# A change to a kernel

A Trainium2 kernel in Tile. Each change is traced through the code before it is run; then its result is given, and at the end why.

## The inputs

From the reference program:

~~~python
D_MODEL = 1024
BATCH = 1
SEQ = 256
DEPTH = 2
DEC_BATCH = 8
DEC_SEQ = 8
PAST_LEN = 2048
PAGE_SIZE = 128
MIX = D_MODEL
G_A = MIX // 4
G_B = MIX // 4
G_C = MIX // 4
G_D = MIX // 4
N_MIXERS = 4
HEAD_DIM = 64
A_HEADS = G_A // HEAD_DIM
CHUNK = 128
POOL_WINDOWS = (2, 4, 8, 16)
POOL_GROUPS = len(POOL_WINDOWS)
POOL_GDIM = G_B // POOL_GROUPS
POOL_BUF = max(POOL_WINDOWS) - 1
SCONV_W = 3
DCONV_W = 31
D_FF = 128 * ((8 * D_MODEL // 3 + 127) // 128)
N_ADA = 9
ALPHA = (2 * DEPTH) ** 0.25
BETA = (8 * DEPTH) ** -0.25
SPLIT_SIZES = (G_A, G_A, G_B, G_C, G_C, G_C, G_D, G_D)
IN_COLS = sum(SPLIT_SIZES)
SPLIT_POINTS = tuple(int(s) for s in np.cumsum(SPLIT_SIZES)[:-1])
kernel_name = "hymba_style_conv_pool_sgu_decoder_step"
_first_inputs = setup_inputs
_narrow_inputs = setup_inputs
~~~

The reference program's inputs, by name, type and shape:

~~~text
x_prompt: float32 [1, 256, 1024]
x_sample: float32 [8, 8, 1024]
state_pool: float32 [2, 8, 15, 256]
state_sconv: float32 [2, 8, 2, 256]
state_dconv: float32 [2, 8, 30, 256]
c_prompt: float32 [1, 1024]
c_sample: float32 [8, 1024]
ln_in_g: float32 [1024]
ln_in_b: float32 [1024]
w_ada: float32 [2, 1024, 9216]
b_ada: float32 [2, 9216]
ffn1_w_gate: float32 [2, 1024, 2816]
ffn1_w_up: float32 [2, 1024, 2816]
ffn1_w_down: float32 [2, 2816, 1024]
w_in: float32 [2, 1024, 2048]
sgu_ln_g: float32 [2, 256]
sgu_ln_b: float32 [2, 256]
sgu_w: float32 [2, 4, 128, 128]
sgu_b: float32 [2, 4, 128]
pool_w: float32 [2, 4, 64, 64]
pool_scale: float32 [2, 256]
sconv_w: float32 [2, 3, 256]
dconv_w: float32 [2, 31, 256]
dconv_b: float32 [2, 256]
conv_ln_g: float32 [2, 256]
conv_ln_b: float32 [2, 256]
out_norm_g: float32 [2, 1024]
w_out: float32 [2, 1024, 1024]
ffn2_w_gate: float32 [2, 1024, 2816]
ffn2_w_up: float32 [2, 1024, 2816]
ffn2_w_down: float32 [2, 2816, 1024]
post_ln_g: float32 [2, 3, 1024]
post_ln_b: float32 [2, 3, 1024]
~~~

## The kernel

This version passes the check below. Parts that the changes do not touch are left out, as marked.

~~~python
import numpy as np
import concourse.bass as bass
import concourse.tile as tile
from concourse import mybir
F32 = mybir.dt.float32
F32R = mybir.dt.float32r
AF = mybir.ActivationFunctionType
ALU = mybir.AluOpType
PSUM = bass.MemoryType.PSUM
P = 128
DM = 1024
NK = DM // P
L = 2
DFF = 2816
NF = DFF // P
NP_ = 256
NB = 8
NT_S = 8
NS = NB * NT_S
N = NP_ + NS
ALPHA = float((2 * L) ** 0.25)
EPS = 1e-5
EPS_RMS = 1e-6
POOL_BUF = 15
WIN = (2, 4, 8, 16)
TOKB = ((0, 128), (128, 256), (192, 320))
UP = 44
DN = 22
U_FFN1 = 0
U_DN1 = UP
U_IN = UP + DN
U_OUT = U_IN + 16
U_FFN2 = U_OUT + 8
U_DN2 = U_FFN2 + UP
U_LAYER = U_DN2 + DN
# ... lines 36 to 43 stand in the diff
        nonlocal n
        cols[name] = (n, n + w)
        n += w
    add("ln_in_g", 8)
    add("ln_in_b", 8)
    for l in range(L):
        for i in range(3):
            add(f"pg{l}{i}", 8)
            add(f"pb{l}{i}", 8)
# ... lines 53 to 62 left out
PC, PN = _pcols()
PLN = PC["b_ada0"][0]
PCHALF = PC["b_ada1"][0]
def ada_parts():
    order = [(0, 0, 0, 4), (0, 1, 0, 4), (0, 0, 4, 4), (0, 1, 4, 4)]
# ... lines 68 to 72 left out
    return order
ADA = ada_parts()
ADA_PIECES = []
for _i, _p in enumerate(ADA):
    _n = _p[3] // 2
    ADA_PIECES += [(_i, _j, _n) for _j in range(_n)]
def ada_schedule():
    at = {0: 4, 2: 4}
    def spread(lo, hi, n):
        for i in range(n):
# ... lines 83 to 99 stand in the diff
    return (2, 2, 4, 6)[u] if u < 4 else u + LOOKAHEAD + 1
class Stream:
    def __init__(self, kk):
        self.kk = kk
        self.total = L * U_LAYER
        self.at = ada_schedule()
        items, nsplit, na = [], 0, 0
        for u in range(self.total):
            for _ in range(self.at.get(u, 0)):
                items.append(("a", na))
                na += 1
            while nsplit < min(ahead(u), self.total):
                if nsplit % 2 == 0:
                    items.append(("w", nsplit // 2))
                nsplit += 1
        self.items = items
        self.index = {it: i for i, it in enumerate(items)}
        self.left = [2 if it[0] == "w" else 1 for it in items]
        self.tiles = {}
        self.issued = 0
        self.u = -1
        self.pos = 8
# ... lines 122 to 132 stand in the diff
            i = self.issued
            if i >= RAW_BUFS and self.left[i - RAW_BUFS] > 0:
                break
            kind, n = self.items[i]
            t = kk.raw.tile([P, 2048], F32, tag="raw", name=f"raw{i}")
            src = kk.io["w_main"][n] if kind == "w" else kk.io["w_ada"][n]
            kk.nc.sync.dma_start(t, src)
# ... lines 140 to 149 left out
    def split_hi(self, n):
        kk, out = self.kk, []
        while self.nsplit < min(n, self.total):
            s = self.nsplit
            it = ("w", s // 2)
            if self.index[it] not in self.tiles:
                break
            raw = self.get(it)[:, (s % 2) * 1024:(s % 2) * 1024 + 1024]
            hi = kk.sp.tile([P, 1024], F32R, tag="whi", name=f"whi{s}")
            lo = kk.sp.tile([P, 1024], F32R, tag="wlo", name=f"wlo{s}")
            kk.nc.scalar.copy(hi, raw)
            self.units[s] = (hi, lo)
            out.append((it, raw, hi, lo))
            self.nsplit += 1
        return out
    def split_lo(self, todo):
        for it, raw, hi, lo in todo:
            self.kk.nc.vector.tensor_tensor(lo, raw, hi, op=ALU.subtract)
            self.done(it)
    def split_until(self, n):
        while self.nsplit < min(n, self.total):
            todo = self.split_hi(self.nsplit + 1)
            assert todo
            self.split_lo(todo)
    def open_budget(self, u=None):
        self.budget += self.at.pop(self.u + 1 if u is None else u, 0)
    def ada(self, n):
        for _ in range(min(n, self.budget)):
            self.kk.ada_mm(self.ada_next)
            self.ada_next += 1
# ... lines 180 to 205 stand in the diff
            self.next_unit()
        assert self.pos + n <= 8
        hi, lo = self.cur
        a, b = self.pos * P, (self.pos + n) * P
        self.pos += n
        return hi[:, a:b], lo[:, a:b]
def sam(ap):
    return ap.rearrange("p (b t) -> p b t", t=NT_S)
class Kern:
# ... lines 215 to 217 left out
        self.io = io
        self.raw, self.sp, self.c, self.t, self.ps = pools
        self.pend = []
        self.st = Stream(self)
    def T(self, name, dt=F32):
        return self.big.tile([P, N], dt, tag="h", name=name)
    def mm(self, name, w=N):
        return self.ps.tile([P, w], F32, tag="mm", bufs=6, name=name)
    def rn(self, name):
        return self.ps.tile([P, 332], F32, tag="rn", bufs=2, name=name)
# ... lines 228 to 230 left out
    def cbc(self, ap, n):
        return ap.unsqueeze(2).to_broadcast(list(ap.shape) + [n])
    def setup(self):
        nc, io = self.nc, self.io
# ... lines 235 to 240 left out
        self.par = c.tile([P, PN], F32, name="par")
# ... lines 242 to 252 left out
        self.o256 = c.tile([P, P], F32, name="o256")
        nc.vector.memset(self.o256, 1.0 / 256)
        self.mhalf = c.tile([P, 3], F32, name="mhalf")
# ... lines 256 to 261 left out
        mv = c.tile([P, 3, 2], F32, name="mvx")
# ... lines 263 to 279 left out
        zs = []
# ... lines 281 to 285 left out
            z = c.tile([P, N], F32, tag="res", bufs=8, name=f"x{k}")
# ... lines 287 to 296 left out
        pm = self.rn("bmean")
# ... lines 298 to 305 left out
        nc.vector.tensor_tensor(w, w, self.cbc(m, 8), op=ALU.subtract)
    def layer_consts(self, l):
        nc, io, c = self.nc, self.io, self.c
        self.wsT = c.tile([P, 4, P], F32, tag="wsT", name=f"wsT{l}")
        nc.sync.dma_start(self.wsT, io["wsT"][:, l])
        self.wsS = c.tile([P, 4, 64], F32, tag="wsS", name=f"wsS{l}")
        nc.sync.dma_start(self.wsS, io["wsS"][:, l])
        self.pw = c.tile([P, 2, P], F32, tag="pw", name=f"pw{l}")
        nc.sync.dma_start(self.pw, io["pw"][:, l])
        self.sgln = c.tile([P, 2, 256], F32, tag="sgln", name=f"sgln{l}")
        nc.sync.dma_start(self.sgln, io["sgln"][:, l])
        self.sgb = c.tile([P, 2, P], F32, tag="sgb", name=f"sgb{l}")
# ... lines 318 to 321 left out
        nc.gpsimd.affine_select(self.wsT, self.wsT, pattern=[[0, 4], [1, P]], compare_op=ALU.is_ge,
                                fill=0.0, base=0, channel_multiplier=-1)
        nc.gpsimd.affine_select(self.wsS, self.wsS, pattern=[[0, 4], [8, 8], [1, 8]], compare_op=ALU.is_ge,
                                fill=0.0, base=64, channel_multiplier=-1)
# ... lines 326 to 333 left out
        ps = self.ada_ps
# ... lines 335 to 366 left out
    def modpars(self, l, i, gname, bname, ks):
        nc = self.nc
        k0, k1 = ks
        n = k1 - k0
        ada = self.ada_sb[l]
        if k0 == 0:
            self.A = self.t.tile([P, NK, 9], F32, tag="modA", bufs=2, name=f"A{l}{i}")
            self.B = self.t.tile([P, NK, 9], F32, tag="modB", bufs=2, name=f"B{l}{i}")
# ... lines 375 to 382 left out
    def gate(self, l, i, half):
        src = self.ada_sb[l][:, (3 * i + 2) * 8:(3 * i + 3) * 8, :]
        if not half:
            return src
        G = self.t.tile([P, NK, 9], F32, tag="G", bufs=1, name=f"G{l}{i}")
        self.nc.vector.tensor_scalar(G, src, 0.5, None, op0=ALU.mult)
        return G
    def stat(self, S, col, srcs, w):
        n = len(srcs)
        for j, (a, b) in enumerate(TOKB):
            for i, src in enumerate(srcs):
# ... lines 394 to 399 stand in the diff
        q = self.t.tile([P, N], F32, tag="sq", bufs=2, name="sq" + nm)
        self.nc.scalar.activation(q, src, AF.Square)
        return q
    def acc_add(self, m, d):
        nc = self.nc
        if m == 0:
# ... lines 406 to 416 stand in the diff
        self.stat(S, 3, [self.accQ], self.k1024)
        self.lv = self.t.tile([P, 12], F32, tag="lnv", bufs=2, name="v" + nm)
# ... lines 419 to 429 stand in the diff
        V(v[:, 6:9], v[:, 0:3], v[:, 0:3], op=ALU.mult)
        V(v[:, 3:6], v[:, 3:6], v[:, 6:9], op=ALU.subtract)
        self.stat(Q7, 0, [q7], self.k1024)
        V(v[:, 3:6], Q7, v[:, 3:6], op=ALU.add)
# ... lines 434 to 446 stand in the diff
            self.nc.tensor.matmul(ps[:, o:o + b - a], r[:, j:j + 1].to_broadcast([P, P]), self.ident[:, a:b],
                                  start=True, stop=True)
    def z_begin(self, zs, rb, nb, nm):
        self.zs, self.rb_, self.nb_, self.zn = zs, rb, nb, nm
        self.xhi, self.xlo = [], []
    def z_pair(self, k0, lead=False):
        nc = self.nc
        ks = (k0, k0 + 1)
        V = nc.vector.tensor_tensor
        xs, his, los = {}, {}, []
        groups = [(k0,), (k0 + 1,)] if lead else [ks]
        for k in ks:
            xs[k] = self.c.tile([P, N], F32, tag="xf", bufs=3, name=f"xf{self.zn}{k}")
            his[k] = self.c.tile([P, N], F32R, tag="xhi", bufs=8, name=f"xhi{self.zn}{k}")
        for grp in groups:
            if self.rb_ is not None:
                for k in grp:
                    V(self.zs[k], self.zs[k], self.rb_, op=ALU.mult)
                for k in grp:
                    V(self.zs[k], self.zs[k], self.nb_, op=ALU.add)
            for k in grp:
# ... lines 468 to 478 stand in the diff
            self.xlo.append(lo)
            los.append((lo, xs[k], his[k]))
        return los
    def z_lo(self, los):
        for lo, x, hi in los:
            self.nc.vector.tensor_tensor(lo, x, hi, op=ALU.subtract)
    def residual(self, gname, bname):
        for k in range(NK):
            z = self.zs[k]
            g0, b0 = PC[gname][0] + k, PC[bname][0] + k
            self.st.abg.append(lambda z=z, g0=g0, b0=b0: self.nc.scalar.activation(
                z, z, AF.Identity, scale=self.apar[:, g0:g0 + 1], bias=self.apar[:, b0:b0 + 1]))
        return self.zs
    def acc3(self, ps, w, x, first, last):
        (hi, lo), (xh, xl) = w, x
        mm = self.nc.tensor.matmul
        mm(ps, hi, xh, start=first, stop=False)
        mm(ps, hi, xl, start=False, stop=False)
        mm(ps, lo, xh, start=False, stop=last)
    def kouter(self, x, banks, first, last):
        mm = self.nc.tensor.matmul
        ws = [self.st.tile() for _ in banks]
        xh, xl = x
        for w, b in zip(ws, banks):
            mm(b, w[0], xh, start=first, stop=False)
            mm(b, w[1], xh, start=False, stop=False)
        for w, b in zip(ws, banks):
# ... lines 506 to 516 stand in the diff
                los = self.z_pair(k + 2)
# ... lines 518 to 526 stand in the diff
        banks = [self.mm(f"zc{nm}{i}") for i in range(4)]
        def params(k):
            if k:
                st.open_budget(2)
            st.ada(4)
            self.ada_adv(3)
            self.modpars(0, 0, gb[0], gb[1], (k, k + 4))
        params(0)
        los = self.z_pair(0, lead=True)
        st.split_until(2)
# ... lines 537 to 549 left out
    def proj(self, p):
        for k in range(NK):
            self.acc3(p, self.st.tile(), self.xk(k), k == 0, k == NK - 1)
        return p
    def ffn(self, nm, G, gb, mid, late, first):
        nc, st = self.nc, self.st
        hs = []
        with self.tc.tile_pool(name="h" + nm, bufs=2 * NF) as self.big:
            return self.ffn_body(nm, G, gb, mid, late, first, hs)
    def ffn_body(self, nm, G, gb, mid, late, first, hs):
        nc, st = self.nc, self.st
        def glu(m, pg, pu):
            sg = self.t.tile([P, N], F32, tag="sg", bufs=2, name=f"sg{nm}{m}")
# ... lines 563 to 576 left out
        xs = self.residual(*gb)
        for m in range(2, NF):
# ... lines 579 to 582 left out
            glu(m, pg, self.proj(self.mm(f"u{nm}{m}")))
        mid()
        self.acc_init(nm)
        for m in range(NK):
            po = self.mm(f"o{nm}{m}")
            if m == 1:
                self.ada_adv(3)
                Gt = G()
                self.evac(p0, Gt, xs[0], 0)
                self.acc_add(0, xs[0])
# ... lines 593 to 599 stand in the diff
                continue
            self.evac(po, Gt, xs[m], m)
            if m < NK - 1:
                self.acc_add(m, xs[m])
# ... lines 604 to 645 stand in the diff
    def mix_body(self, l, gb, G, late):
        nc, st, io, tp, mp = self.nc, self.st, self.io, self.t, self.mp
        nm = f"m{l}"
        par = self.par
        outs = []
        V = nc.vector
        def Y(name):
            return mp.tile([P, N], F32, tag="y", bufs=8, name=name)
        eD, cD, eB, eBs, eC, eCs = [], [], [], [], [], []
        for j in range(2):
            a = mp.tile([P, 286], F32, name=f"eD{l}{j}")
            b = mp.tile([P, 40, 38], F32, tag="cD", bufs=2, name=f"cD{l}{j}")
            nc.gpsimd.memset(a[:, 0:30], 0.0)
            nc.gpsimd.dma_start(b[:, 32:40, 0:30], io["pre_d"][:, l, j])
            eD.append(a)
            cD.append(b)
        for j in range(2):
            for lst, lss, w, nme in ((eB, eBs, 15, "b"), (eC, eCs, 2, "c")):
                a = mp.tile([P, w + NP_], F32, name=f"e{nme}{l}{j}")
                b = mp.tile([P, NB, w + 8], F32, name=f"es{nme}{l}{j}")
                nc.gpsimd.memset(a[:, 0:w], 0.0)
# ... lines 667 to 673 stand in the diff
        aD = [mp.tile([P, N], F32, name=f"aD{l}{j}") for j in range(2)]
        sgs = []
        for j in range(2):
            sg = tp.tile([P, N], F32, tag="sg", bufs=2, name=f"sgm{l}{j}")
            nc.scalar.activation(sg, gg[j], AF.Sigmoid)
            sgs.append(sg)
# ... lines 680 to 707 stand in the diff
            pl.append(o)
            sp = [mp.tile([P, 271], F32, tag="sp", bufs=2, name=f"s{i}p{l}{j}") for i in range(2)]
            ss = [mp.tile([P, NB, 23], F32, tag="ss", bufs=2, name=f"s{i}s{l}{j}") for i in range(2)]
            cp, cs_, sh = e, es, 1
            for g in range(2 * j + 2):
                np_, nss = sp[g % 2], ss[g % 2]
                lo = sh * 2 - 1
                p0 = 0 if g < 2 * j + 1 else 64
                V.tensor_tensor(np_[p0:P, lo:271], cp[p0:P, lo:271], cp[p0:P, lo - sh:271 - sh], op=ALU.add)
                V.tensor_tensor(nss[p0:P, :, lo:23], cs_[p0:P, :, lo:23], cs_[p0:P, :, lo - sh:23 - sh], op=ALU.add)
                if g // 2 == j:
                    q = slice(64 * (g % 2), 64 * (g % 2) + 64)
                    V.tensor_tensor(o[q, 0:16], np_[q, 15:31], self.inv[q, j, 0:16], op=ALU.mult)
                    V.scalar_tensor_tensor(o[q, 16:NP_], np_[q, 31:271], self.inv[q, j, 16:17], e[q, 31:271],
                                           op0=ALU.mult, op1=ALU.subtract)
                    V.scalar_tensor_tensor(sam(o[q, NP_:N]), nss[q, :, 15:23], self.inv[q, j, 16:17],
                                           es[q, :, 15:23], op0=ALU.mult, op1=ALU.subtract)
# ... lines 725 to 886 stand in the diff
        gname, bname = "ln_in_g", "ln_in_b"
        for l in range(L):
            def late(l=l, i=1):
                self.ada_adv(3)
                if i < 3:
                    self.modpars(l, i, f"pg{l}{i - 1}", f"pb{l}{i - 1}", (0, NK))
                elif l + 1 < L:
                    self.modpars(l + 1, 0, f"pg{l}2", f"pb{l}2", (0, NK))
            if l == 0:
                self.z_begin(xs, None, None, "f0")
            else:
                self.z_begin(xs, *self.ln_finish(xs[NK - 1]), f"f{l}")
            xs = self.ffn(f"f{l}", lambda: self.gate(l, 0, True), (gname, bname),
# ... lines 900 to 902 left out
            xs = self.mixers(l, (gname, bname), lambda: self.gate(l, 1, False), lambda: late(i=2))
            gname, bname = f"pg{l}1", f"pb{l}1"
            self.z_begin(xs, *self.ln_finish(xs[NK - 1]), f"h{l}")
            xs = self.ffn(f"h{l}", lambda: self.gate(l, 2, True), (gname, bname), lambda: None,
                          lambda: late(i=3), False)
            gname, bname = f"pg{l}2", f"pb{l}2"
        rb, nb = self.ln_finish(xs[NK - 1])
# ... lines 910 to 918 left out
def tile_trunk(tc, io):
    with tc.tile_pool(name="raw", bufs=RAW_BUFS) as raw, \
         tc.tile_pool(name="sp", bufs=SPLIT_BUFS) as sp, \
         tc.tile_pool(name="c", bufs=1) as c, \
         tc.tile_pool(name="t", bufs=1) as t, \
         tc.tile_pool(name="ps", bufs=1, space=PSUM) as ps:
# ... lines 925 to 940 left out
def _mix_tiles(wi, wo):
    i, o = _tiles(wi), _tiles(wo)
    out = []
    for k in range(NK):
        out += [i[k, m] for m in (12, 13, 14, 15, 4)]
    out += [i[k, 5] for k in range(NK)]
    for k in range(NK):
# ... lines 948 to 960 stand in the diff
    io = {}
    x = np.concatenate([a["x_prompt"].reshape(NP_, DM), a["x_sample"].reshape(NS, DM)], 0)
    io["x"] = x
    ct = np.zeros((P, NK, 32), f32)
    cc = np.concatenate([a["c_prompt"], a["c_sample"]], 0)
    ct[:, :, :9] = cc.T.reshape(NK, P, 9).transpose(1, 0, 2)
    io["cT"] = ct
    tiles = []
    for l in range(L):
        tiles += _ffn_tiles(a["ffn1_w_gate"][l], a["ffn1_w_up"][l], a["ffn1_w_down"][l], 4 if l == 0 else CH)
# ... lines 971 to 979 left out
        l, part, m0, nm = ADA[p]
# ... lines 981 to 984 left out
    par = np.zeros((P, PN), f32)
# ... lines 986 to 1020 left out
    pw = np.zeros((P, L, 2, P), f32)
# ... lines 1022 to 1025 left out
    sgln = np.stack([a["sgu_ln_g"], a["sgu_ln_b"]], 1)
# ... lines 1027 to 1044 left out
def kernel(**inputs):
# ... lines 1046 to 1049 left out
    io = {}
    for name, v in arrays.items():
        io[name] = nc.dram_tensor("in_" + name, v.shape, mybir.dt.from_np(v.dtype), kind="ExternalInput").ap()
    for name, s in _OUTS.items():
        io[name] = nc.dram_tensor("out_" + name, s, F32, kind="ExternalOutput").ap()
# ... lines 1055 to 1072 left out
~~~

## The check

Each version is built for the chip and then run in the instruction-level simulator with its race detector on. The run must end, and the outputs must be finite and agree with the reference within bounds. A version can fail by a data race, a semaphore race, a deadlock, NaN or inf, wrong values, a read of memory that it has not written, or a refusal by the build. The simulator fills memory that was never written with NaN and refuses most reads of bytes that still belong to an earlier tile. Tile gives a tile its slot at its first write; tiles of one tag take their slots in the order in which the code first writes them, while other ready work may be reordered; a deadlock over slots is found when the kernel is built. The race detector takes semaphore waits and drains, with what follows from them, as order. Queue order serves between TensorE's matmuls and transposes, except in the row-tile case below; on another engine it does not order a compute instruction's write after an earlier compute instruction's read, whatever the distance. It also counts as data races, when nothing orders them, two engines on one PSUM bank and 32-partition quadrant, reads included; two matmuls from different row tiles of one tiling mode into one bank and quadrant; and two Pool instructions in which different Q7 cores both read or both write the same 16 partitions, the cores being counted from each operand's start partition. A wait on an engine's compute instruction covers its earlier compute instructions. Most reads of SBUF or PSUM bytes last written under another tensor's name are refused, padding included.

## Change 1, to the kernel above

~~~diff
--- before.py
+++ after.py
@@ -36,8 +36,10 @@
 RAW_BUFS = 5
 SPLIT_BUFS = 6
 LOOKAHEAD = 4
-BG_PER_UNIT = 6
 CH = 5
+WO_ORDER = (0, 1, 5, 2, 6, 3, 4, 7)
+LN_ADA = (1, 2)
+PE_UNIT, PE_ADA, DVE_SPLIT, DVE_TAP = 3.3, 1.05, 1.15, 0.465
 def _pcols():
     cols, n = {}, 0
     def add(name, w):
@@ -83,17 +85,18 @@
             u = lo + (i * (hi - lo)) // n
             at[u] = at.get(u, 0) + 1
     spread(8, 62, 12)
-    at[U_IN] = 4
-    spread(U_IN + 6, U_OUT + 3, 12)
-    at[U_OUT + 4] = 4
-    at[U_FFN2] = 4
-    spread(U_FFN2 + 12, U_LAYER - 6, 4)
+    at[U_IN] = 2
+    spread(U_IN + 6, U_OUT, 8)
+    at[U_OUT] = 8
+    at[U_FFN2] = 2
+    spread(U_FFN2 + 8, U_LAYER - 6, 8)
     b = U_LAYER
-    at[b] = 4
-    spread(b + 8, b + 62, 4)
-    at[b + U_IN] = 4
-    spread(b + U_IN + 6, b + U_OUT + 3, 8)
-    at[b + U_OUT + 4] = 4
+    at[b] = 2
+    spread(b + 8, b + 60, 6)
+    at[b + U_IN] = 2
+    spread(b + U_IN + 6, b + U_OUT, 4)
+    at[b + U_OUT] = 8
+    at[b + U_FFN2] = 2
     assert sum(at.values()) == len(ADA_PIECES), (sum(at.values()), len(ADA_PIECES))
     return at
 def ahead(u):
@@ -122,11 +125,13 @@
         self.nsplit = 0
         self.ada_next = 0
         self.budget = 0
+        self.keep = 0
+        self.hold = False
+        self.defer = False
         self.cur = None
         self.units = {}
-        self.bg = []
         self.abg = []
-        self.bg_rate = BG_PER_UNIT
+        self.hook = None
     def pump(self):
         kk = self.kk
         while self.issued < len(self.items):
@@ -180,26 +185,24 @@
             self.budget -= 1
     def next_unit(self):
         kk = self.kk
-        kk.ada_adv(3)
+        if not self.defer:
+            kk.ada_adv(3)
         self.open_budget()
-        while self.budget:
-            self.ada(1)
+        nada = max(self.budget - self.keep, 0)
+        self.ada(nada)
         kk.ada_adv(1)
         self.u += 1
-        self.split_until(ahead(self.u))
-        for _ in range(min(self.bg_rate, len(self.bg))):
-            self.bg.pop(0)()
+        todo = [] if self.hold else self.split_hi(ahead(self.u))
+        if self.hook:
+            self.hook(self.u % U_LAYER - U_IN, nada)
+        self.split_lo(todo)
+        assert self.nsplit > self.u
         for _ in range(min(2, len(self.abg))):
             self.abg.pop(0)()
         self.cur = self.units.pop(self.u)
         self.pos = 0
     def flush_abg(self, n):
         for _ in range(min(n, len(self.abg))):
-            self.abg.pop(0)()
-    def drain(self):
-        while self.bg:
-            self.bg.pop(0)()
-        while self.abg:
             self.abg.pop(0)()
     def tile(self, n=1):
         if self.pos == 8:
@@ -394,6 +397,7 @@
                 self.nc.tensor.matmul(S[:, col + j:col + j + 1], src[:, a:b], w, start=(i == 0), stop=(i == n - 1))
     def acc_init(self, nm):
         self.nm = nm
+        self.qlast = None
         self.accS = self.t.tile([P, N], F32, tag="accS", bufs=1, name="S" + nm)
         self.accQ = self.t.tile([P, N], F32, tag="accQ", bufs=1, name="Q" + nm)
     def square(self, src, nm):
@@ -406,11 +410,16 @@
             self.d0 = d
             nc.scalar.activation(self.accQ, d, AF.Square)
             return
-        q = self.square(d, f"{self.nm}{m}")
+        self.flush_q()
         nc.vector.tensor_tensor(self.accS, self.d0 if m == 1 else self.accS, d, op=ALU.add)
-        nc.vector.tensor_tensor(self.accQ, self.accQ, q, op=ALU.add)
+        self.qlast = self.square(d, f"{self.nm}{m}")
+    def flush_q(self):
+        if self.qlast is not None:
+            self.nc.vector.tensor_tensor(self.accQ, self.accQ, self.qlast, op=ALU.add)
+            self.qlast = None
     def ln_begin(self):
         nc, nm = self.nc, self.nm
+        self.flush_q()
         self.lrt, self.lnt = self.rn("rb" + nm), self.rn("nb" + nm)
         S = self.lrt[:, 320:332]
         self.stat(S, 0, [self.accS], self.k1024)
@@ -419,11 +428,16 @@
         nc.scalar.copy(self.lv[:, 0:6], S[:, 0:6])
     def ln_finish(self, dl):
         nc, st, nm = self.nc, self.st, self.nm
-        rt, nt, v = self.lrt, self.lnt, self.lv
         V = nc.vector.tensor_tensor
         st.open_budget()
+        n = ahead(st.u)
+        def split(k):
+            st.split_lo(st.split_hi(min(st.nsplit + k, n)))
+        todo = st.split_hi(min(st.nsplit + 1, n))
         q7 = self.square(dl, nm + "7")
-        st.ada(1)
+        self.ln_begin()
+        rt, nt, v = self.lrt, self.lnt, self.lv
+        st.split_lo(todo)
         S7, Q7 = nt[:, 320:323], rt[:, 326:329]
         self.stat(S7, 0, [dl], self.k1024)
         V(v[:, 0:3], S7, v[:, 0:3], op=ALU.add)
@@ -434,13 +448,15 @@
         nc.vector.tensor_scalar(v[:, 3:6], v[:, 3:6], 0.0, EPS, op0=ALU.max, op1=ALU.add)
         r = self.t.tile([P, 6], F32, tag="lnr", bufs=2, name="r" + nm)
         nc.gpsimd.tensor_tensor(r[:, 0:3], v[:, 3:6], self.mhalf, op=ALU.pow)
+        split(1)
         nc.vector.scalar_tensor_tensor(r[:, 3:6], v[:, 0:3], -1.0, r[:, 0:3], op0=ALU.mult, op1=ALU.mult)
-        st.ada(2)
+        st.ada(LN_ADA[0])
         self.ada_adv(1)
         self.bcast(r[:, 0:3], rt)
         self.bcast(r[:, 3:6], nt)
+        split(1)
         self.ada_adv(2)
-        st.ada(1)
+        st.ada(LN_ADA[1])
         return rt[:, 0:N], nt[:, 0:N]
     def bcast(self, r, ps):
         for j, (o, a, b) in enumerate(((0, 0, 128), (128, 0, 128), (256, 64, 128))):
@@ -468,11 +484,16 @@
                 V(sam(xs[k][:, NP_:N]), sam(self.zs[k][:, NP_:N]), self.cbc(self.A[:, k, 1:9], NT_S), op=ALU.mult)
             for k in grp:
                 V(sam(xs[k][:, NP_:N]), sam(xs[k][:, NP_:N]), self.cbc(self.B[:, k, 1:9], NT_S), op=ALU.add)
+            first = lead and grp[0] == k0
             for k in grp:
-                nc.scalar.activation(xs[k][:, 0:NP_], self.zs[k][:, 0:NP_], AF.Identity,
-                                     scale=self.A[:, k, 0:1], bias=self.B[:, k, 0:1])
-            for k in grp:
-                nc.scalar.copy(his[k], xs[k])
+                for o in (his, xs) if first else (xs,):
+                    nc.scalar.activation(o[k][:, 0:NP_], self.zs[k][:, 0:NP_], AF.Identity,
+                                         scale=self.A[:, k, 0:1], bias=self.B[:, k, 0:1])
+                    if first and o is his:
+                        nc.scalar.copy(his[k][:, NP_:N], xs[k][:, NP_:N])
+            if not first:
+                for k in grp:
+                    nc.scalar.copy(his[k], xs[k])
         for k in ks:
             lo = self.c.tile([P, N], F32R, tag="xlo", bufs=8, name=f"xlo{self.zn}{k}")
             self.xhi.append(his[k])
@@ -506,11 +527,12 @@
             mm(b, w[0], xl, start=False, stop=last)
     def xk(self, k):
         return self.xhi[k], self.xlo[k]
-    def zchunk(self, nm, n):
+    def zchunk(self, nm, n, mid=None):
         st = self.st
         self.z_lo(self.z_pair(0, lead=True))
         self.ada_adv(1)
         banks = [self.mm(f"zc{nm}{i}") for i in range(n)]
+        st.defer = True
         for k in range(0, NK, 2):
             if k + 2 < NK:
                 todo = st.split_hi(st.u + LOOKAHEAD + 2)
@@ -518,9 +540,12 @@
                 st.split_lo(todo)
                 self.z_lo(los)
             self.kouter(self.xk(k), banks, k == 0, False)
+            if k == 0:
+                st.defer = False
+                self.ada_adv(3)
+            if k == 4 and mid:
+                mid()
             self.kouter(self.xk(k + 1), banks, False, k + 2 == NK)
-            if k == 0:
-                self.ada_adv(3)
         return banks
     def zchunk0(self, nm, gb):
         st = self.st
@@ -593,7 +618,6 @@
             for k in range(NF):
                 if m == NK - 1 and k == NF // 2:
                     late()
-                    self.ln_begin()
                 self.acc3(po, st.tile(), hs[k], k == 0, k == NF - 1)
             if m == 0:
                 p0 = po
@@ -604,42 +628,50 @@
         return xs
     def evac(self, po, G, d, m):
         nc = self.nc
-        t = self.t.tile([P, NS], F32, tag="evs", bufs=2, name=f"evs{self.nm}{m}")
-        nc.vector.tensor_tensor(sam(t), sam(po[:, NP_:N]), self.cbc(G[:, m, 1:9], NT_S), op=ALU.mult)
-        nc.vector.scalar_tensor_tensor(d[:, 0:NP_], po[:, 0:NP_], G[:, m, 0:1], d[:, 0:NP_],
-                                       op0=ALU.mult, op1=ALU.add)
-        nc.vector.tensor_tensor(d[:, NP_:N], d[:, NP_:N], t, op=ALU.add)
-    def rms_stat(self, nm, ys, eps):
+        t = self.t.tile([P, N], F32, tag="sg", bufs=2, name=f"evs{self.nm}{m}")
+        if m == NK - 1:
+            self.flush_q()
+            nc.vector.tensor_tensor(sam(t[:, NP_:N]), sam(po[:, NP_:N]), self.cbc(G[:, m, 1:9], NT_S), op=ALU.mult)
+            nc.vector.scalar_tensor_tensor(d[:, 0:NP_], po[:, 0:NP_], G[:, m, 0:1], d[:, 0:NP_],
+                                           op0=ALU.mult, op1=ALU.add)
+            nc.vector.tensor_tensor(d[:, NP_:N], d[:, NP_:N], t[:, NP_:N], op=ALU.add)
+            return
+        nc.vector.tensor_tensor(sam(t[:, NP_:N]), sam(po[:, NP_:N]), self.cbc(G[:, m, 1:9], NT_S), op=ALU.mult)
+        nc.scalar.activation(t[:, 0:NP_], po[:, 0:NP_], AF.Copy, scale=G[:, m, 0:1])
+        self.flush_q()
+        nc.vector.tensor_tensor(d, d, t, op=ALU.add)
+    def rms_sq(self, nm, ys):
+        out = []
+        for j in range(2):
+            q = self.mp.tile([P, N], F32, tag="rsq", bufs=4, name=f"sqrm{nm}{j}")
+            self.nc.scalar.activation(q, ys[j], AF.Square)
+            out.append(q)
+        return out
+    def rms_stat(self, nm, qs, eps):
         nc = self.nc
         ps = self.rn("rr" + nm)
         S = ps[:, 320:323]
-        qs = [self.square(ys[j], f"rm{nm}{j}") for j in range(2)]
         self.stat(S, 0, qs, self.o256[:, 0:1])
-        v = self.t.tile([P, 6], F32, tag="rmv", bufs=2, name=f"rv{nm}")
+        v = self.t.tile([P, 6], F32, tag="rmv", bufs=4, name=f"rv{nm}")
         nc.vector.tensor_scalar(v[:, 0:3], S, eps, None, op0=ALU.add)
         nc.gpsimd.tensor_tensor(v[:, 3:6], v[:, 0:3], self.mhalf, op=ALU.pow)
         return ps, v
-    def rms_apply(self, l, grp, ys, pv, dst=None):
-        nc = self.nc
-        ps, v = pv
-        self.bcast(v[:, 3:6], ps)
-        rb = ps[:, 0:N]
+    def rms_mul(self, l, grp, ys, rb):
         ong = self.pc(f"ong{l}")
         for j in range(2):
             kk = grp * 2 + j
-            nc.vector.scalar_tensor_tensor(ys[j], ys[j], ong[:, kk:kk + 1], rb, op0=ALU.mult, op1=ALU.mult)
+            self.nc.vector.scalar_tensor_tensor(ys[j], ys[j], ong[:, kk:kk + 1], rb[:, 0:N], op0=ALU.mult, op1=ALU.mult)
+    def rms_hi(self, l, grp, ys):
         res = []
         for j in range(2):
-            if dst is None:
-                hi = self.mp.tile([P, N], F32R, tag="mhl", bufs=12, name=f"mh{l}{grp}{j}")
-                lo = self.mp.tile([P, N], F32R, tag="mhl", bufs=12, name=f"ml{l}{grp}{j}")
-            else:
-                hi, lo = dst[:, 2 * j, :], dst[:, 2 * j + 1, :]
-            nc.scalar.copy(hi, ys[j])
+            hi = self.c.tile([P, N], F32R, tag="xhi", bufs=8, name=f"mh{l}{grp}{j}")
+            lo = self.c.tile([P, N], F32R, tag="xlo", bufs=8, name=f"ml{l}{grp}{j}")
+            self.nc.scalar.copy(hi, ys[j])
             res.append((hi, lo))
+        return res
+    def rms_lo(self, ys, res):
         for j in range(2):
-            nc.vector.tensor_tensor(res[j][1], ys[j], res[j][0], op=ALU.subtract)
-        return res
+            self.nc.vector.tensor_tensor(res[j][1], ys[j], res[j][0], op=ALU.subtract)
     def mixers(self, l, gb, G, late):
         with self.tc.tile_pool(name=f"mix{l}", bufs=1) as self.mp:
             return self.mix_body(l, gb, G, late)
@@ -667,7 +699,10 @@
                 nc.gpsimd.dma_start(b[:, :, 0:w], io["pre_" + nme][:, l, j])
                 lst.append(a)
                 lss.append(b)
-        banks = self.zchunk(nm, CH)
+        def sig_table():
+            t = mp.tile([P, 1], F32, name=f"sgt{l}")
+            nc.scalar.activation(t, self.mhalf[:, 0:1], AF.Sigmoid)
+        banks = self.zchunk(nm, CH, sig_table)
         ga, gg = banks[0:2], banks[2:4]
         w0 = PC[f"dcw{l}"][0]
         b0 = PC[f"dcb{l}"][0]
@@ -680,28 +715,37 @@
         for j in range(2):
             V.tensor_tensor(eD[j][:, 30:286], ga[j][:, 0:NP_], sgs[j][:, 0:NP_], op=ALU.mult)
             V.tensor_tensor(cD[j][:, 32:40, 30:38], sam(ga[j][:, NP_:N]), sam(sgs[j][:, NP_:N]), op=ALU.mult)
-        for j in range(2):
+        def dtap0(j):
             halo = bass.AP(tensor=eD[j].tensor, offset=eD[j].offset, ap=[eD[j].ap[0], [8, 32], [1, 38]])
             nc.scalar.copy(cD[j][:, 0:32, :], halo)
             nc.scalar.activation(aD[j].rearrange("p (c t) -> p c t", t=8), cD[j][:, :, 0:8], AF.Identity,
                                  scale=par[:, w0 + j:w0 + j + 1], bias=par[:, b0 + j:b0 + j + 1])
             outs.append((io["o_dp"][l, j], eD[j][:, 256:286]))
             nc.scalar.dma_start(io["o_ds"][l, j], cD[j][:, 32:40, 8:38])
-        def tap(i, j):
+        def dtap(i, j):
             o = aD[j].rearrange("p (c t) -> p c t", t=8)
             wv = par[:, w0 + 2 * i + j:w0 + 2 * i + j + 1]
             return lambda: V.scalar_tensor_tensor(o, cD[j][:, :, i:i + 8], wv, o, op0=ALU.mult, op1=ALU.add)
-        for i in range(1, 31):
-            st.bg += [tap(i, 0), tap(i, 1)]
+        taps = [dtap(i, j) for i in range(1, 31) for j in range(2)]
+        work = {}
+        self.credit = 1.5
+        def hook(u, nada):
+            self.credit = min(self.credit, 1.0) + PE_UNIT + PE_ADA * nada - DVE_SPLIT
+            for cost, fn in work.pop(u, ()):
+                fn()
+                self.credit -= cost
+            while taps and self.credit > 0.0:
+                taps.pop(0)()
+                self.credit -= DVE_TAP
+        def at(u, cost, fn):
+            work.setdefault(u, []).append((cost, fn))
+        st.hook = hook
         def bcopy(j, px):
             nc.scalar.copy(eB[j][:, 15:271], px[:, 0:NP_])
             nc.scalar.copy(eBs[j][:, :, 15:23], sam(px[:, NP_:N]))
             outs.append((io["o_bp"][l, j], eB[j][:, 256:271]))
             outs.append((io["o_bs"][l, j], eBs[j][:, :, 8:23]))
-        bcopy(0, banks[4])
-        xs = self.residual(*gb)
-        bcopy(1, self.proj(self.mm(f"xb{l}1")))
-        pl = []
+        yA, yB, yC, pl, gu, mix, vs = [], [], [], [], [], {}, {}
         def pool(j):
             e, es = eB[j], eBs[j]
             o = Y(f"pl{l}{j}")
@@ -725,162 +769,227 @@
                 cp, cs_ = np_, nss
                 sh *= 2
             V.tensor_tensor(o[:, 0:16], o[:, 0:16], e[:, 15:31], op=ALU.subtract)
-        pv = [self.mm(f"pv{l}{b}", 256) for b in range(3)]
-        for k in range(NK):
-            hi, lo = st.tile(2)
-            for b, (s, e) in enumerate(TOKB):
-                f, la = k == 0, k == NK - 1
-                nc.tensor.matmul(pv[b], self.xhi[k][:, s:e], hi, start=f, stop=False)
-                nc.tensor.matmul(pv[b], self.xhi[k][:, s:e], lo, start=False, stop=False)
-                nc.tensor.matmul(pv[b], self.xlo[k][:, s:e], hi, start=False, stop=la)
+        def pool_mm():
+            for jj in range(2):
+                pb = self.mm(f"pb{l}{jj}")
+                nc.tensor.matmul(pb, self.pw[:, jj, :], pl[jj], start=True, stop=True)
+                yb = pl[jj]
+                a = PC[f"psc{l}"][0] + jj
+                nc.scalar.activation(yb, pb, AF.Copy, scale=par[:, a:a + 1])
+                yB.append(yb)
         vb = []
-        for b in range(3):
-            v = mp.tile([P, 256], F32, name=f"v{l}{b}")
-            nc.scalar.activation(v, pv[b], AF.Gelu)
-            vb.append(v)
-        pool(0)
-        gu = []
+        mv = tp.tile([P, 3, 2], F32, tag="mv", bufs=1, name=f"mv{l}")
+        rv = tp.tile([P, 9], F32, tag="rv", bufs=1, name=f"rva{l}")
+        def value():
+            pv = [self.mm(f"pv{l}{b}", 256) for b in range(3)]
+            for k in range(NK):
+                hi, lo = st.tile(2)
+                for b, (s, e) in enumerate(TOKB):
+                    f, la = k == 0, k == NK - 1
+                    nc.tensor.matmul(pv[b], self.xhi[k][:, s:e], hi, start=f, stop=False)
+                    nc.tensor.matmul(pv[b], self.xhi[k][:, s:e], lo, start=False, stop=False)
+                    nc.tensor.matmul(pv[b], self.xlo[k][:, s:e], hi, start=False, stop=la)
+            for b in range(3):
+                v = mp.tile([P, 256], F32, name=f"v{l}{b}")
+                nc.scalar.activation(v, pv[b], AF.Gelu)
+                vb.append(v)
         def up(j):
             pu = self.proj(self.mm(f"u{l}{j}"))
             g = Y(f"gu{l}{j}")
             nc.scalar.activation(g, pu, AF.Gelu)
             gu.append(g)
-        up(0)
-        mv = tp.tile([P, 3, 2], F32, tag="mv", bufs=1, name=f"mv{l}")
-        for b in range(3):
-            bs = tp.tile([P, 6], F32, tag="bs", bufs=3, name=f"bs{l}{b}")
-            V.bn_stats(bs, vb[b])
-            V.bn_aggr(mv[:, b, :], bs)
-        rv = tp.tile([P, 9], F32, tag="rv", bufs=1, name=f"rva{l}")
-        V.tensor_scalar(rv[:, 0:3], mv[:, :, 1], EPS, None, op0=ALU.add)
-        nc.gpsimd.tensor_tensor(rv[:, 3:6], rv[:, 0:3], self.mhalf, op=ALU.pow)
-        pool(1)
-        V.scalar_tensor_tensor(rv[:, 6:9], mv[:, :, 0], -1.0, rv[:, 3:6], op0=ALU.mult, op1=ALU.mult)
-        up(1)
-        for b in range(3):
-            nc.scalar.activation(vb[b], vb[b], AF.Identity, scale=rv[:, 3 + b:4 + b], bias=rv[:, 6 + b:7 + b])
+        def v_stat():
+            for b in range(3):
+                bs = tp.tile([P, 6], F32, tag="bs", bufs=3, name=f"bs{l}{b}")
+                V.bn_stats(bs, vb[b])
+                V.bn_aggr(mv[:, b, :], bs)
+            V.tensor_scalar(rv[:, 0:3], mv[:, :, 1], EPS, None, op0=ALU.add)
+            nc.gpsimd.tensor_tensor(rv[:, 3:6], rv[:, 0:3], self.mhalf, op=ALU.pow)
+        def v_norm():
+            V.scalar_tensor_tensor(rv[:, 6:9], mv[:, :, 0], -1.0, rv[:, 3:6], op0=ALU.mult, op1=ALU.mult)
+            for b in range(3):
+                nc.scalar.activation(vb[b], vb[b], AF.Identity, scale=rv[:, 3 + b:4 + b], bias=rv[:, 6 + b:7 + b])
+        def v_gain():
+            for i, op in ((0, ALU.mult), (1, ALU.add)):
+                for b in range(3):
+                    V.tensor_tensor(vb[b], vb[b], self.sgln[:, i, :], op=op)
+            outs.append((io["o_vp"][l], vb[1]))
+            outs.append((io["o_vs"][l], vb[2][64:128, :]))
+        pts = []
+        def spatial():
+            for jj in range(2):
+                pt = self.mm(f"pm{l}{jj}")
+                for hh in range(2):
+                    h = 2 * jj + hh
+                    o = pt[64 * hh:64 * hh + 64]
+                    for cc in range(2):
+                        nc.tensor.matmul(o[:, cc * P:(cc + 1) * P], vb[cc][:, h * 64:(h + 1) * 64],
+                                         self.wsT[:, h, :], start=True, stop=True)
+                    nc.tensor.matmul(o[:, NP_:N], vb[2][64:128, h * 64:(h + 1) * 64],
+                                     self.wsS[64:128, h, :], start=True, stop=True)
+                pts.append(pt)
+        def spatial_gate():
+            for jj, pt in enumerate(pts):
+                y = tp.tile([P, N], F32, tag="sg", bufs=2, name=f"yA{l}{jj}")
+                bP = self.sgb[:, jj, :].unsqueeze(1).to_broadcast([P, 2, P])
+                bS = self.sgb[:, jj, 0:8].unsqueeze(1).to_broadcast([P, 8, 8])
+                V.tensor_tensor(y[:, 0:NP_].rearrange("p (c t) -> p c t", c=2),
+                                pt[:, 0:NP_].rearrange("p (c t) -> p c t", c=2), bP, op=ALU.add)
+                V.tensor_tensor(sam(y[:, NP_:N]), sam(pt[:, NP_:N]), bS, op=ALU.add)
+                V.tensor_tensor(gu[jj], gu[jj], y, op=ALU.mult)
+                yA.append(gu[jj])
         s0 = PC[f"scw{l}"][0]
-        yB, yC, yA, mix, vs = [], [], [], {}, {}
-        def cconv(j, gcs, phc):
+        gcs, phc, pgb = [], [], []
+        def cin(j):
+            pgc = self.proj(self.mm(f"gc{l}{j}"))
+            g = tp.tile([P, N], F32, tag="sg", bufs=2, name=f"gcs{l}{j}")
+            nc.scalar.copy(g, pgc)
+            gcs.append(g)
+            phc.append(self.proj(self.mm(f"hc{l}{j}")))
+        def cconv(j):
             e, es = eC[j], eCs[j]
-            V.tensor_tensor(e[:, 2:258], phc[:, 0:NP_], gcs[:, 0:NP_], op=ALU.mult)
-            V.tensor_tensor(es[:, :, 2:10], sam(phc[:, NP_:N]), sam(gcs[:, NP_:N]), op=ALU.mult)
+            V.tensor_tensor(e[:, 2:258], phc[j][:, 0:NP_], gcs[j][:, 0:NP_], op=ALU.mult)
+            V.tensor_tensor(es[:, :, 2:10], sam(phc[j][:, NP_:N]), sam(gcs[j][:, NP_:N]), op=ALU.mult)
             outs.append((io["o_cp"][l, j], e[:, 256:258]))
             outs.append((io["o_cs"][l, j], es[:, :, 8:10]))
             y = Y(f"yC{l}{j}")
-            for i in range(3):
+            yC.append(y)
+            wv = par[:, s0 + j:s0 + j + 1]
+            nc.scalar.activation(y[:, 0:NP_], e[:, 0:NP_], AF.Copy, scale=wv)
+            nc.scalar.activation(sam(y[:, NP_:N]), es[:, :, 0:8], AF.Copy, scale=wv)
+        def ctaps(j):
+            e, es, y = eC[j], eCs[j], yC[j]
+            for i in (1, 2):
                 wv = par[:, s0 + 2 * i + j:s0 + 2 * i + j + 1]
                 for o, s in ((y[:, 0:NP_], e[:, i:i + NP_]), (sam(y[:, NP_:N]), es[:, :, i:i + 8])):
-                    if i == 0:
-                        nc.scalar.activation(o, s, AF.Copy, scale=wv)
-                    else:
-                        V.scalar_tensor_tensor(o, s, wv, o, op0=ALU.mult, op1=ALU.add)
-            yC.append(y)
-        def cin(j):
-            pgc = self.proj(self.mm(f"gc{l}{j}"))
-            gcs = tp.tile([P, N], F32, tag="sg", bufs=2, name=f"gcs{l}{j}")
-            nc.scalar.copy(gcs, pgc)
-            return gcs
-        gcs = cin(0)
-        for i, op in ((0, ALU.mult), (1, ALU.add)):
-            for b in range(3):
-                V.tensor_tensor(vb[b], vb[b], self.sgln[:, i, :], op=op)
-        outs.append((io["o_vp"][l], vb[1]))
-        outs.append((io["o_vs"][l], vb[2][64:128, :]))
-        phc = self.proj(self.mm(f"hc{l}0"))
-        cconv(0, gcs, phc)
-        for jj in range(2):
-            pb = self.mm(f"pb{l}{jj}")
-            nc.tensor.matmul(pb, self.pw[:, jj, :], pl[jj], start=True, stop=True)
-            yb = Y(f"yB{l}{jj}")
-            a = PC[f"psc{l}"][0] + jj
-            nc.scalar.activation(yb, pb, AF.Copy, scale=par[:, a:a + 1])
-            yB.append(yb)
-        gcs = cin(1)
-        vs[1] = self.rms_stat(f"{l}1", yB, EPS_RMS)
-        phc = self.proj(self.mm(f"hc{l}1"))
-        cconv(1, gcs, phc)
-        for jj in range(2):
-            pt = self.mm(f"pm{l}{jj}")
-            for hh in range(2):
-                h = 2 * jj + hh
-                o = pt[64 * hh:64 * hh + 64]
-                for cc in range(2):
-                    nc.tensor.matmul(o[:, cc * P:(cc + 1) * P], vb[cc][:, h * 64:(h + 1) * 64],
-                                     self.wsT[:, h, :], start=True, stop=True)
-                nc.tensor.matmul(o[:, NP_:N], vb[2][64:128, h * 64:(h + 1) * 64],
-                                 self.wsS[64:128, h, :], start=True, stop=True)
-            y = Y(f"yA{l}{jj}")
-            bP = self.sgb[:, jj, :].unsqueeze(1).to_broadcast([P, 2, P])
-            bS = self.sgb[:, jj, 0:8].unsqueeze(1).to_broadcast([P, 8, 8])
-            V.tensor_tensor(y[:, 0:NP_].rearrange("p (c t) -> p c t", c=2),
-                            pt[:, 0:NP_].rearrange("p (c t) -> p c t", c=2), bP, op=ALU.add)
-            V.tensor_tensor(sam(y[:, NP_:N]), sam(pt[:, NP_:N]), bS, op=ALU.add)
-            V.tensor_tensor(y, y, gu[jj], op=ALU.mult)
-            yA.append(y)
-        pgb = self.proj(self.mm(f"gb{l}0"))
-        V.tensor_tensor(yC[0], yC[0], pgb, op=ALU.mult)
-        mix[1] = self.rms_apply(l, 1, yB, vs[1])
-        vs[0] = self.rms_stat(f"{l}0", yA, EPS_RMS)
-        pgb = self.proj(self.mm(f"gb{l}1"))
-        V.tensor_tensor(yC[1], yC[1], pgb, op=ALU.mult)
-        banks = [self.mm(f"wo{l}{m}") for m in range(CH)]
-        order = [(1, 0), (1, 1), (0, 0), (0, 1), (2, 0), (2, 1), (3, 0), (3, 1)]
-        mx = lambda k: mix[order[k][0]][order[k][1]]
-        self.kouter(mx(0), banks, True, False)
-        mix[0] = self.rms_apply(l, 0, yA, vs[0])
-        vs[2] = self.rms_stat(f"{l}2", yC, EPS_RMS)
-        self.kouter(mx(1), banks, False, False)
-        st.drain()
-        self.conv_mean(l, aD)
-        self.kouter(mx(2), banks, False, False)
-        mix[2] = self.rms_apply(l, 2, yC, vs[2])
-        self.kouter(mx(3), banks, False, False)
-        self.conv_stat(l, aD)
-        self.kouter(mx(4), banks, False, False)
-        yD = self.conv_act(l, aD)
-        self.kouter(mx(5), banks, False, False)
-        vs[3] = self.rms_stat(f"{l}3", yD, EPS_RMS)
+                    V.scalar_tensor_tensor(o, s, wv, o, op0=ALU.mult, op1=ALU.add)
+        def cgate(j):
+            V.tensor_tensor(yC[j], yC[j], pgb[j], op=ALU.mult)
+        def sq(grp, ys):
+            vs[grp] = self.rms_sq(f"{l}{grp}", ys)
+        def rms(grp, eps=EPS_RMS):
+            vs[grp] = self.rms_stat(f"{l}{grp}", vs[grp], eps)
+        at(9, 1.3, v_stat)
+        at(10, 0.1, v_norm)
+        at(12, 0.5, lambda: cconv(0))
+        at(14, 0.5, lambda: cconv(1))
+        bcopy(0, banks[4])
+        dtap0(0)
+        dtap0(1)
+        pool(0)
+        xs = self.residual(*gb)
+        bcopy(1, self.proj(self.mm(f"xb{l}1")))
+        value()
+        up(0)
+        up(1)
+        cin(0)
+        cin(1)
+        for j in range(2):
+            p = self.proj(self.mm(f"gb{l}{j}"))
+            g = Y(f"gbs{l}{j}")
+            nc.scalar.copy(g, p)
+            pgb.append(g)
+        def ada(n):
+            for _ in range(n):
+                self.ada_adv(3)
+                st.ada(1)
+                self.ada_adv(1)
+        st.hook = None
+        self.xhi, self.xlo = [], []
+        st.open_budget()
+        while taps:
+            taps.pop(0)()
+        banks = []
+        order = [(2, 0), (2, 1), (3, 0), (3, 1), (1, 0), (1, 1), (0, 0), (0, 1)]
+        def mx(k):
+            return mix[order[k][0]][order[k][1]]
+        def ko(k):
+            if k == 0:
+                banks.extend(self.mm(f"wo{l}{m}") for m in range(CH))
+            self.kouter(mx(k), banks, k == 0, False)
+        def bc(grp):
+            ps, v = vs[grp]
+            self.bcast(v[:, 3:6], ps)
+        def mul(grp, ys):
+            self.rms_mul(l, grp, ys, vs[grp][0])
+            mix[grp] = self.rms_hi(l, grp, ys)
+        def lo(grp, ys):
+            self.rms_lo(ys, mix[grp])
+        pmn = self.rn(f"cmn{l}")
+        for j in range(2):
+            nc.tensor.matmul(pmn[:, 0:N], self.o256, aD[j], start=(j == 0), stop=(j == 1))
+        ctaps(0)
+        ada(1)
+        for j in range(2):
+            V.tensor_tensor(aD[j], aD[j], pmn[:, 0:N], op=ALU.subtract)
+        sq(4, aD)
+        ctaps(1)
+        cgate(0)
+        cgate(1)
+        sq(2, yC)
+        rms(4, EPS)
+        ada(1)
+        v_gain()
+        bc(4)
+        for j in range(2):
+            V.tensor_tensor(aD[j], aD[j], vs[4][0][:, 0:N], op=ALU.mult)
+            g0, b0 = PC[f"clg{l}"][0] + j, PC[f"clb{l}"][0] + j
+            nc.scalar.activation(aD[j], aD[j], AF.Silu, scale=par[:, g0:g0 + 1], bias=par[:, b0:b0 + 1])
+        sq(3, aD)
+        rms(2)
+        pool(1)
+        spatial()
+        ada(2)
+        rms(3)
+        bc(2)
+        mul(2, yC)
+        pool_mm()
+        sq(1, yB)
+        spatial_gate()
+        lo(2, yC)
+        sq(0, yA)
+        bc(3)
+        mul(3, aD)
+        rms(1)
+        lo(3, aD)
+        self.ada_adv(3)
+        st.keep = 99
+        ko(0)
+        ko(1)
+        rms(0)
+        ada(9)
+        st.keep = 0
+        bc(1)
+        mul(1, yB)
+        lo(1, yB)
+        ko(2)
+        bc(0)
+        mul(0, yA)
+        lo(0, yA)
         self.ada_adv(3)
         Gt = G()
         self.acc_init(nm)
-        dst = mp.tile([P, 4, N], F32R, tag="cD", bufs=2, name=f"mD{l}")
-        mix[3] = self.rms_apply(l, 3, yD, vs[3], dst)
-        for m in range(CH):
-            for k in range(6, NK):
-                self.acc3(banks[m], st.tile(), mx(k), False, k == NK - 1)
-            self.evac(banks[m], Gt, xs[m], m)
-            self.acc_add(m, xs[m])
-        for dst, src in outs:
-            nc.sync.dma_start(dst, src)
-        for m in range(CH, NK):
-            po = self.mm(f"wo{l}{m}")
-            for k in range(NK):
+        st.flush_abg(99)
+        ko(3)
+        ko(4)
+        ko(5)
+        st.hook = None
+        st.hold = True
+        for m in WO_ORDER:
+            if m == NK - 1:
+                late()
+            po = banks[m] if m < CH else self.mm(f"wo{l}{m}")
+            for k in range(6 if m < CH else 0, NK):
                 self.acc3(po, st.tile(), mx(k), k == 0, k == NK - 1)
             self.evac(po, Gt, xs[m], m)
             if m < NK - 1:
                 self.acc_add(m, xs[m])
-        late()
-        self.ln_begin()
+            if m == WO_ORDER[2]:
+                for dst, src in outs:
+                    nc.sync.dma_start(dst, src)
+        mix.clear()
+        st.hold = False
         return xs
-    def conv_mean(self, l, aD):
-        nc = self.nc
-        pmn = self.rn(f"cmn{l}")
-        for j in range(2):
-            nc.tensor.matmul(pmn[:, 0:N], self.o256, aD[j], start=(j == 0), stop=(j == 1))
-        for j in range(2):
-            nc.vector.tensor_tensor(aD[j], aD[j], pmn[:, 0:N], op=ALU.subtract)
-    def conv_stat(self, l, aD):
-        self.cv = self.rms_stat(f"c{l}", aD, EPS)
-    def conv_act(self, l, aD):
-        nc = self.nc
-        ps, v = self.cv
-        self.bcast(v[:, 3:6], ps)
-        for j in range(2):
-            nc.vector.tensor_tensor(aD[j], aD[j], ps[:, 0:N], op=ALU.mult)
-            g0, b0 = PC[f"clg{l}"][0] + j, PC[f"clb{l}"][0] + j
-            nc.scalar.activation(aD[j], aD[j], AF.Silu, scale=self.par[:, g0:g0 + 1], bias=self.par[:, b0:b0 + 1])
-        return aD
     def run(self):
         nc = self.nc
         xs = self.setup()
@@ -948,13 +1057,11 @@
         out += [i[k, 2], i[k, 3]]
     for m in (0, 1, 8, 10, 9, 11, 6, 7):
         out += [i[k, m] for k in range(NK)]
-    ks = (2, 3, 0, 1, 4, 5, 6, 7)
+    ks = (4, 5, 6, 7, 2, 3, 0, 1)
     for k in ks[:6]:
         out += [o[k, m] for m in range(CH)]
-    for m in range(CH):
-        out += [o[k, m] for k in ks[6:]]
-    for m in range(CH, 8):
-        out += [o[k, m] for k in ks]
+    for m in WO_ORDER:
+        out += [o[k, m] for k in (ks[6:] if m < CH else ks)]
     return out
 def _layout(a):
     f32 = np.float32
~~~

### Trace

1. The diff in order.
   - Constants: `BG_PER_UNIT` goes; `WO_ORDER`, `LN_ADA` and the cost numbers come.
   - `ada_schedule` is redistributed.
   - `Stream` gets `keep`, `hold`, `defer` and `hook`, and loses `bg` and `drain`. `next_unit` uses `split_hi`, hook, `split_lo`.
   - `acc_add` delays the accQ add through `qlast`. `ln_finish` now calls `ln_begin` and performs splits.
   - `z_pair` writes the first xhi directly from z. `zchunk` gets `defer` and `mid`.
   - `evac` uses tag "sg" instead of "evs". The rms functions are split, with new tag "rsq" (4) and "rmv" at 4. Mix operands move to c tags "xhi"/"xlo" (8 each).
   - `mix_body` is reordered with hooks at unit numbers. The host order becomes `ks = (4, 5, 6, 7, 2, 3, 0, 1)` plus `WO_ORDER`.

2. Does the ada total still match the assert? Old: 8+12+4+12+4+4+4 = 48, plus 4+4+4+8+4 = 24, giving 72. New: 8+12+2+8+8+2+8 = 48, plus 2+6+2+4+8+2 = 24, giving 72. No explicit `at[...] =` overwrites a spread: 72..80 lies below U_OUT = 82, and 98..150 lies below 156. Nine parts of 8 column tiles per layer, four pieces per part, make 36 pieces a layer. With parts taken in order of use (lines 68-72 are left out), layer 0's `late(i=2)` needs 32 and has 38. Its `late(i=3)` needs 44 and has 48. Layer 1's `late(i=1)` needs 56 and has 56, the last opened at unit 207, against a `late` near 220. Its `late(i=2)` needs 68 and has 70.

3. Do the mixer's units line up with the hook keys? Tiles: zchunk 40 (units 0-4), xb 8 (unit 5), value 16 (6-7), up 16 (8-9), cin 32 (10-13), gb 16 (14-15); total 128. The hook runs on entry to units 5..15. `at(9, 1.3, v_stat)` follows `value()`. `cconv(0)` runs on entry to 12, after `phc.append` of unit 11. `cconv(1)` runs on entry to 14, after unit 13. The first tap pops at unit 5, and `dtap0(0)`, `dtap0(1)` precede it. Leftover taps go in `while taps:` before `pmn` reads aD. Every read has its writer in front.

4. Does the output half match the host order? `order` is groups 2,3,1,0, that is k = 4,5,6,7,2,3,0,1, equal to `ks`. `ko(0..5)` takes 30 tiles; the last loop takes 2 for m<5 and 8 for m=5,6,7, so 10+24 = 34. Total 64 = 8 units. Both sides walk `WO_ORDER`. `start` is k == 0 only, and m<5 starts at k=6, so the `ko(0)` start holds.

5. Can `hold` leave a unit unsplit? `ko(5)` ends in unit U_OUT+3 = 85, where `split_hi(ahead(85))` has reached 90. The loop needs units up to 89, so `assert self.nsplit > self.u` holds. Raw order: eight ada items precede w43. With RAW_BUFS = 5, w43 waits for the fourth ada item, and four are consumed before `ko(0)` by ada(1), ada(1), ada(2). w44 waits for the fifth, consumed in `ada(9)` before `ko(2)`; units 88 and 89 split at u=84 and 85, in `ko(3)` and `ko(4)`. Even a `break` at u=82 or 83 would leave nsplit at 86. After the hold, w45, w46, two ada items and w47 are exactly five in flight, which `ln_finish` and `zchunk` consume in a workable order.

6. Can whi/wlo slots (6) block? After the hold the splits reach 93 in `ln_finish` and 95 in `zchunk`. Unit 94 takes unit 88's slot, whose matmuls precede. It does not block.

7. PSUM tag "rn" (2): pmn, rr4, rr2, rr3, rr1, rr0. rr2 needs pmn, read by the aD subtract before `rms(2)`. rr3 needs rr4, read by the aD multiply before `rms(3)`. rr1 needs rr2, finished at `mul(2, yC)`; rr0 needs rr3, finished at `mul(3, aD)` before `rms(0)`. `ln_begin`'s two come later. No cycle.

8. PSUM tag "mm" (6): pm 2 plus pb 2 are read before the wo banks. The five wo banks leave one. wo5 is written third, after bank 0 is evacuated, and takes a freed bank; wo6 and wo7 take freed banks too. The ada body (lines 335-366) is left out, but the earlier version also ran ada pieces with five wo banks open at U_OUT+4. The new `ada` calls `ada_adv(3)` before each piece, and `self.ada_adv(3)` stands before `ko(0)`. In `zchunk` an `ada_adv(1)` precedes the banks, and `defer` moves the rest behind five open banks. At most one ada bank beside them is the printed pattern; the hidden body is not guessed at.

9. SBUF rotations. "rsq" 4: sq3 takes sq4's slots after `rms(4)`, sq1 takes sq2's after `rms(2)`, sq0 takes sq3's after `rms(3)`. "y": pl 2, gu 2, yC 2, gbs 2 = 8 of 8, with no reuse. "rmv": the fifth takes rv4's slot, read by `bc(4)`. "sg" 2: sgm, gcs, yA, evs each end before a successor needs the slot. "xhi"/"xlo": mix tiles come after the last gb projection, eight of each. Space in mp shrinks: 12 mhl go, 4 rsq come, each 1280 bytes.

10. Are the statistics right? m runs 0,1,5,2,6,3,4,7. m=0 sets d0 and accQ; the second is m=1, so `self.d0 if m == 1` initialises accS. `flush_q` at m=7's evac folds in the last square, and `ln_finish` adds dl separately. "sq" holds at most two live.

11. `evac` needs the residual activations: `st.flush_abg(99)` stands before `ko(3)`, and `next_unit` has drained two a unit since unit 5. Copy with a per-partition scale from PSUM is a form ScalarE takes. VectorE and ScalarE reading `po` in one bank is a collision on the chip, which the Trainium skill's PSUM page counts for reads too; both act on one tile, and Tile serialises two engines on one bank of a tensor.

12. `z_pair` first group: xhi's prompt columns come from z, its sample columns from xs after both VectorE steps, and xs's prompt columns after that. Both halves are written before `z_lo` reads. `sig_table` reads mhalf, read elsewhere by the pow operations, and nothing reads its output. `yb = pl[jj]` is overwritten from pb, which depends on the matmul reading pl.

13. Weighing: no fault was followed through to failure. The riskiest new access is the ada work with five banks open, closed by `self.ada_adv(3)` before `st.keep = 99` and inside `ada`. Next is `hold`, closed by nsplit = 90 against last unit 89. The forecast is a pass, with the residual doubt in the unseen ada stages.

Verdict before the run: it passes the check (chance of passing: 80 in 100).

### Result

The version passed the check.

## Why change 1 passed

A near version deadlocked:

~~~text
DeadlockException: Deadlock detected!
Tile wo04_3917 (needed by I-3973, InstMatmult from kernel.py::524) is waiting for a slot of tag 'mm' of pool 'ps' (bufs=6); all of that tag's slots are held by adp32_3824, adp36_3938, wo00_3913, wo01_3914, wo02_3915, wo03_3916.
Tile raw86_3987 (needed by I-3988, InstDMACopy from kernel.py::144) is waiting for a slot of tag 'raw' of pool 'raw' (bufs=5); all of that tag's slots are held by raw81_3843, raw82_3926, raw83_3936, raw84_3947, raw85_3957.
If the tiles on a line above must be live at the same time, raise bufs= for their tag or give some of them another tag.
  line 1159, in kernel: with tile.TileContext(nc) as tc:
~~~

From that version to this one:

~~~diff
--- before.py
+++ after.py
@@ -953,8 +953,11 @@
         rms(1)
         lo(3, aD)
+        self.ada_adv(3)
+        st.keep = 99
         ko(0)
         ko(1)
         rms(0)
         ada(9)
+        st.keep = 0
         bc(1)
         mul(1, yB)
~~~

The tightest place is the "mm" tag, six slots, while the five `wo` banks accumulate. `st.open_budget()` opens the eight pieces of `at[U_OUT]`; `ada(1)`, `ada(1)` and `ada(2)` use four. The first `st.tile()` of `ko(0)` enters `next_unit`, which spends `max(self.budget - self.keep, 0)`. With `st.keep = 99` that is zero, so no new ada tile is opened during `ko(0)` and `ko(1)`. One ada tile plus five banks is six. The remaining four pieces go through `ada(9)`, which calls `ada_adv(3)` before each piece, and `st.keep = 0` follows.

Without these lines the budget of four is spent at once inside `next_unit`, before `kouter`'s first matmul, with `ada_adv(1)` only once after it. The message shows the result: `adp32`, `adp36` and `wo00` to `wo03` hold all six slots and `wo04` waits. Two ada tiles plus five banks is seven. Likely pieces 32 to 35 share `adp32` and piece 36 opens `adp36`, since 30 pieces precede `U_OUT`; the ada body is left out. The `raw86` line is likely a consequence. Which of the added lines alone would suffice is not run. The deciding rule, that tiles of one tag are first written in code order and wait for a slot, and that under `tc.manual_schedule()` an instruction that has to wait holds up everything written after it on its engine, comes from the check's stated rules, the message and the Tile page.

On a chip. No chip run of this version is shown, and a pass in the simulator leaves that open.

The trace in hindsight. The forecast was right. Step 8 found the place and step 13 quoted the lines, but neither said that `keep` stops `next_unit` from spending the four remaining pieces; that is what decides it.

Step 8 is false in "with five wo banks open at U_OUT+4". There the old code had already issued the evacuation of bank 0, leaving four. Five were open at `U_OUT+1`, where the old spread put one piece in each layer; layer 0's piece at `U_OUT` ran on entry to the unit, before the first write of the banks.

Steps 2 and 8 lean on left-out lines: the ada order and the ada body. The recounts in steps 2 to 7 and 9 hold. The result settles the ada-bank doubt for the build and the simulator.

To carry over. When background matmuls share a PSUM tag with long-lived accumulation banks, count the slots at the first write of every bank, including tiles opened inside the weight-fetch call, and check what limits that call's budget.
